# A change to a kernel

A Trainium2 kernel in Tile for eight cores. Each change is traced through the code before it is run; then its result is given, and at the end why.

## The inputs

From the reference program:

~~~python
D_MODEL = 1024
BATCH = 1
SEQ = 1024
DEPTH = 1
CHUNK = 64
D_MIX = D_MODEL
D_POOL = D_MIX // 2
POOL_WINDOWS = (2, 4, 8, 16)
N_POOL_GROUPS = len(POOL_WINDOWS)
POOL_GROUP = D_POOL // N_POOL_GROUPS
D_SGU = D_MIX - D_POOL
SGU_HEADS = 4
SGU_HEAD_DIM = D_SGU // SGU_HEADS
SGU_BLOCK = 128
D_IN = D_POOL + 2 * D_SGU
PEER_HEADS = 8
N_KEYS = 128
N_EXPERTS = N_KEYS * N_KEYS
PEER_TOPK = 16
D_QUERY = 256
D_HALF = D_QUERY // 2
PEER_TOKEN_BLOCK = 128
EPS = 1e-6
kernel_name = "hybrid_pool_sgu_peer_block"
_drawn_inputs = setup_float32
def setup_float32(seed: int = 0) -> dict:
    key = jax.random.key(0)
    ks = jax.random.split(key, 16)
    f32 = jnp.float32
    L, D = DEPTH, D_MODEL
    x = jax.random.normal(ks[0], (BATCH, SEQ, D), f32)
    norm1_g = 1.0 + 0.02 * jax.random.normal(ks[1], (L, D), f32)
    w_in = jax.random.normal(ks[2], (L, D, D_IN), f32) * D ** -0.5
    pool_w = jax.random.normal(ks[3], (L, N_POOL_GROUPS, POOL_GROUP, POOL_GROUP), f32) * POOL_GROUP ** -0.5
    pool_scale = 1.0 + 0.02 * jax.random.normal(ks[4], (L, D_POOL), f32)
    sgu_norm_g = 1.0 + 0.02 * jax.random.normal(ks[5], (L, D_SGU), f32)
    sgu_w = jax.random.normal(ks[6], (L, SGU_HEADS, SGU_BLOCK, SGU_BLOCK), f32) * SGU_BLOCK ** -0.5
    sgu_b = 1.0 + 0.02 * jax.random.normal(ks[7], (L, SGU_HEADS, SGU_BLOCK), f32)
    w_out = jax.random.normal(ks[8], (L, D_MIX, D), f32) * D_MIX ** -0.5
    norm2_g = 1.0 + 0.02 * jax.random.normal(ks[9], (L, D), f32)
    peer_wq = jax.random.normal(ks[10], (L, D, PEER_HEADS * D_QUERY), f32) * D ** -0.5
    peer_keys = jax.random.normal(ks[11], (L, 2, PEER_HEADS, N_KEYS, D_HALF), f32) * D_HALF ** -0.5
    peer_u = jax.random.normal(ks[12], (L, N_EXPERTS, D), f32) * D ** -0.5
    peer_v = jax.random.normal(ks[13], (L, N_EXPERTS, D), f32) * PEER_HEADS ** -0.5
    final_g = 1.0 + 0.02 * jax.random.normal(ks[14], (D,), f32)
    return {"x": x, "norm1_g": norm1_g, "w_in": w_in, "pool_w": pool_w,
            "pool_scale": pool_scale, "sgu_norm_g": sgu_norm_g, "sgu_w": sgu_w,
            "sgu_b": sgu_b, "w_out": w_out, "norm2_g": norm2_g, "peer_wq": peer_wq,
            "peer_keys": peer_keys, "peer_u": peer_u, "peer_v": peer_v,
            "final_g": final_g}
def setup_float32(seed=0):
    import zlib
    import numpy as np
    out = dict(_drawn_inputs(seed))
    spreads = {}
    factors = {'pool_scale': 11.663,
     'sgu_norm_g': 17.765,
     'sgu_b': 16.108,
     'norm2_g': 9.971,
     'final_g': 8.182}
    for name, (base, spread) in spreads.items():
        noise = np.random.default_rng([zlib.crc32(name.encode()), seed]).standard_normal(out[name].shape)
        drawn = base * np.exp(spread * noise) if base else spread * noise
        out[name] = __import__('jax').numpy.asarray(drawn.astype(out[name].dtype))
    for name, factor in factors.items():
        out[name] = (out[name] * factor).astype(out[name].dtype)
    return out
def setup_inputs():
    return {k: jnp.asarray(v).astype(jnp.bfloat16) for k, v in setup_float32(0).items()}
~~~

## The kernel

This version passes the check below. Parts that the changes do not touch are left out, as marked.

~~~python
from contextlib import ExitStack
import numpy as np
import ml_dtypes
import concourse.bass as bass
import concourse.tile as tile
from concourse import mybir
P = 128
ALL = [list(range(8))]
AF = mybir.ActivationFunctionType
OP = mybir.AluOpType
AX = mybir.AxisListType
F32 = mybir.dt.float32
BF = mybir.dt.bfloat16
I32 = mybir.dt.int32
NEG = -3.0e38
WINDOWS = (2, 4, 8, 16)
def input_shard_spec():
    c = ("core_a", "core_b", "hbm")
    return {"peer_wq": (None, None, c), "peer_keys": (None, None, c, None, None)}
def _bands():
    main = np.zeros((8, P, 4, P), np.float32)
    halo = np.zeros((8, 16, 4, 16), np.float32)
    for c in range(8):
        for g, w in enumerate(WINDOWS):
            for t in range(P):
                pos = c * P + t
                n = min(pos + 1, w)
                for s in range(t - n + 1, t + 1):
                    if s >= 0:
# ... lines 30 to 35 left out
def kernel(tc: tile.TileContext, ins: dict, outs: list) -> None:
# ... lines 37 to 46 left out
    iota_i_d = nc.inline_tensor(np.tile(np.arange(P, dtype=np.int32), (P, 1)), name="iotai_c")
    TB, GT = 16, 32
    NS = 40
    ND = P - NS
    T2 = 0
    NU = ND - T2
    DD, XO = NU, NU - 64
    HN = ND - 80
    UB = 12
    iota_e_d = nc.inline_tensor(
        np.tile(np.repeat(np.arange(P, dtype=np.float32), TB), (P, 1)).astype(b16), name="iotae_c")
# ... lines 58 to 66 left out
    ):
# ... lines 68 to 70 left out
        def at(off, shape, dt, name):
            return mem.tile(shape, dt, name=name, offset=off)
        def in_(region, shape, dt, name):
            n = int(np.prod(shape[1:])) * sizes[dt]
            off = cursor[region]
            cursor[region] = off + (n + 31) // 32 * 32
            assert cursor[region] <= limit[region], (region, name)
            return mem.tile(shape, dt, name=name, offset=off)
# ... lines 79 to 83 left out
        def load_w_in(c, k, n, eng=nc.sync):
            eng.dma_start(out=w_in_s[:, c, k:k + n, :], in_=w_in_v[:, c, k:k + n, :])
# ... lines 86 to 128 left out
        EARLY = 4
# ... lines 130 to 135 left out
        def rstd_of(ms, rows, nm, lo=0, eps=1e-6):
            r = in_("G", [P, 1], F32, nm + "_r")
            nc.gpsimd.tensor_scalar(r[lo:lo + rows, :], ms, eps, None, OP.add)
            nc.gpsimd.tensor_tensor(r[lo:lo + rows, :], r[lo:lo + rows, :], mhalf[lo:lo + rows, :], OP.pow)
            return r[lo:lo + rows, :]
        def keep_warm(n):
            for _ in range(n):
                pw = pp.tile([P, 512], F32, name="pw", tag="g")
                nc.tensor.matmul(pw[:], warm[:, 0:P], warm[:], start=True, stop=True)
# ... lines 145 to 149 left out
        pt = pp.tile([P, 1024], BF, name="pt", tag="tr")
# ... lines 151 to 163 left out
        pt = pp.tile([P, 1024], BF, name="pt", tag="tr")
# ... lines 165 to 170 left out
        pt = pp.tile([P, 1024], BF, name="pt", tag="tr")
# ... lines 172 to 177 left out
        pa = pp.tile([P, 512], F32, name="pa", tag="a")
        pv = pp.tile([P, 512], F32, name="pv", tag="b")
        ph = pp.tile([P, 512], F32, name="ph", tag="b")
        pu = pp.tile([P, 512], F32, name="pu", tag="a")
# ... lines 182 to 187 left out
        pt = pp.tile([P, 1024], BF, name="pt", tag="tr")
# ... lines 189 to 202 left out
        pg = pp.tile([P, 512], F32, name="pg", tag="g")
# ... lines 204 to 212 left out
        nc.scalar.activation(a_s[:], pa[:], AF.Copy, scale=r1)
        nc.vector.tensor_scalar(ah_s[:], ph[:], r1h[:], None, OP.mult)
        ug = in_("E1", [P, 512], BF, "ug")
        nc.scalar.activation(ug[:], pu[:], AF.Gelu_apprx_tanh, scale=r1)
        abT = in_("E1", [P, 8, P], BF, "abT")
        pd = pp.tile([P, 512], F32, name="pd", tag="a")
# ... lines 219 to 224 left out
        dT = in_("E1", [P, 512], BF, "dT")
        nc.scalar.copy(dT[:], pd[:])
        py = pp.tile([P, 512], F32, name="py", tag="b")
        for g in range(4):
# ... lines 229 to 233 left out
        uT = pp.tile([P, 1024], BF, name="pt", tag="tr")
# ... lines 235 to 239 left out
        ph0 = pp.tile([P, 512], F32, name="ph0", tag="a")
        ph1 = pp.tile([P, 512], F32, name="ph1", tag="b")
        for n, phn in enumerate((ph0, ph1)):
# ... lines 243 to 248 left out
            if n == 0:
                ms2 = in_("E1", [P, 1], F32, "ms2")
                nc.vector.tensor_scalar(ms2[:], ss2[:, 0:1], 1e-6, None, OP.add)
        r2 = rstd_of(ss2[:, 1:2], P, "n2", eps=ms2[:])
        xb = in_("E1", [P, 1024], BF, "xb")
        xbT = at(104 * 1024, [P, 8, P], BF, "xbT")
        pts = [pp.tile([P, 1024], BF, name="pt", tag=tag) for tag in ("tr", "tr", "g")]
        nc.vector.tensor_scalar(xb[:, 0:512], h_s[:, 0:512], r2, None, OP.mult)
        nc.scalar.activation(xb[:, 512:1024], ph1[:], AF.Copy, scale=r2)
        for pt, ks in ((pts[0], (0, 1, 2)), (pts[1], (5, 6, 7)), (pts[2], (3, 4))):
# ... lines 259 to 267 left out
        xall = at(65536, [P, 8, 8, P], BF, "xall")
        Gsb = [at((96 + 8 * c) * 1024, [P, 8, 16, GT], BF, f"Gs{c}") for c in range(2)]
        Gr = [at((80 + 8 * c) * 1024, [P, 8, 16, GT], BF, f"Gr{c}") for c in range(2)]
        fin = in_("L1", [P, 1024], BF, "fin")
# ... lines 272 to 275 left out
        v_v = v_tab.rearrange("(c i p) d -> c p i d", c=8, p=P)[bass.ds(pid, 1)].rearrange("c p i d -> (c p) i d")
        iota_e = in_("L1", [P, P, TB], BF, "iota_e")
        keysT = in_("G", [P, 2, P], BF, "keysT")
        pt = pp.tile([P, 1024], BF, name="pt", tag="tr")
# ... lines 280 to 283 left out
        for p in range(2):
            pt = pp.tile([P, 1024], BF, name="pt", tag="tr")
            for k in range(8):
                nc.tensor.transpose(pt[:, k * P:(k + 1) * P], wq_s[:, k, p * P:(p + 1) * P], ident[:])
            eng = nc.scalar.copy if p else nc.vector.tensor_copy
            eng(wqT[:, p].rearrange("p k d -> p (k d)"), pt[:])
        wk = at(100 * 1024, [P, 8, 256], BF, "wk")
        for k2 in range(4):
            pk = pp.tile([P, 2, 256], F32, name="pk", tag="a" if k2 % 2 else "b")
            for k in range(2):
                for p in range(2):
                    nc.tensor.matmul(pk[:, k, p * P:(p + 1) * P], wqT[:, p, k2 * 2 + k, :], keysT[:, p, :],
                                     start=True, stop=True)
            eng = nc.scalar.copy if k2 % 2 else nc.vector.tensor_copy
            eng(wk[:, k2 * 2:k2 * 2 + 2, :], pk[:])
        uT_s = at(32 * 1024, [P, 8, 2048], BF, "uT_s")
        def u_transpose(i):
            pt = pp.tile([P, 1024], BF, name="pt", tag="tr")
            for k in range(8):
                nc.tensor.transpose(pt[:, k * P:(k + 1) * P], u_h[i // 8][:, i % 8, k * P:(k + 1) * P], ident[:])
            eng = nc.scalar.copy if i % 3 else nc.vector.tensor_copy
            eng(uT_s[:, :, i * P:(i + 1) * P], pt[:].rearrange("p (k e) -> p k e", e=P))
        for i in range(2):
# ... lines 307 to 317 left out
        def after_exchange(dst):
            nc.gpsimd.tensor_copy(dst, xall[0:1, 0:dst.shape[1], 0, 0:2])
# ... lines 320 to 334 left out
        for q4 in range(4):
            for i in range(2 + q4, min(EARLY, 3 + q4)):
                u_transpose(i)
            pq = pp.tile([P, 512], F32, name="pq", tag="a" if q4 % 2 else "b")
# ... lines 339 to 354 left out
        nc.vector.tensor_scalar(ii[:, :, 0, :], t16[:, :, 0, :].bitcast(I32), 127, 7,
                                OP.bitwise_and, OP.logical_shift_left)
        nc.vector.tensor_scalar(ii[:, :, 1, :], t16[:, :, 1, :].bitcast(I32), 127, None, OP.bitwise_and)
        mx = in_("L1", [P, 8], F32, "mx")
        nc.vector.scalar_tensor_tensor(mx[:], t16[:, :, 0, 0], 1.0, t16[:, :, 1, 0], OP.add, OP.add)
# ... lines 360 to 385 left out
        nc.vector.tensor_scalar(ij[:, 0, :], bb, 7, 127, OP.logical_shift_right, OP.bitwise_and)
        nc.vector.tensor_scalar(ij[:, 1, :], bb, 127, None, OP.bitwise_and)
        nc.vector.tensor_copy(lists[:, 0:2, :], ij[:])
        eg = in_("L1", [P, 8, 16], F32, "eg")
# ... lines 390 to 396 left out
        for lo, hi, sem in ((0, 2, 1), (2, 3, 4)):
            pt = pp.tile([P, 1024], BF, name="pt", tag="tr")
# ... lines 399 to 406 left out
        PZ = {}
        def u_block(b):
            i, hf = b // 2, b % 2
            pz = PZ[b] = pp.tile([P, 512], F32, name="pz", tag="a" if hf else "b")
            for k in range(8):
                nc.tensor.matmul(pz[:, 0:4 * NU], uT_s[:, k, i * P:(i + 1) * P],
                                 xall[:, hf * 4:hf * 4 + 4, k, 0:NU], start=k == 0, stop=k == 7)
        def u_act(b):
            i, hf = b // 2, b % 2
            nc.scalar.activation(act_h[i // 8][:, i % 8, hf * 4:hf * 4 + 4, :],
                                 PZ[b][:, 0:4 * NU].rearrange("p (r t) -> p r t", t=NU), AF.Gelu_apprx_tanh)
# ... lines 418 to 422 left out
        tasks, where = [], {}
        def task(name, eng, cost, deps=(), prio=0.0, fn=None, dma=None, need=None):
            tasks.append((prio, len(tasks), name, eng, cost, tuple(deps), fn, dma, need))
            where[name] = eng
        fin_at, clk = {}, dict(PE=0.0, DVE=0.0, ACT=0.0, POOL=0.0, SP=0.0)
        dma_busy = []
        def dma_end(ready, dur):
            for lo, hi in sorted(dma_busy):
                if ready + dur <= lo:
                    break
                ready = max(ready, hi)
            dma_busy.append((ready, ready + dur))
            return ready + dur
        U1 = 4 * NU * 8 * 0.000515
        VS = (32 - UB) * U1 + 6.0
        ST = 9.2
        NG = NS + T2
        ORDER = list(range(NG))
        TGT = {n: 3.0 + k * (VS + 5.5 * ST - 16.0) / NG for k, n in enumerate(ORDER)}
# ... lines 442 to 445 left out
        ysp = pp.tile([P, 8, 64], F32, name="ysp", tag="tr")
# ... lines 447 to 451 left out
        TMP = (184, 186, 188)
        slots = {"u": [(off, 0.0) for off in (14, 174, 176, 178, 184, 186)], "v": [(off, 0.0) for off in (28, 30, 164, 166, 182, 188)]}
        row, retired = {}, set()
        def take(kind, n):
            slots[kind].sort(key=lambda a: a[1])
            off = slots[kind].pop(0)[0]
            row[kind, n] = (at(off * 1024, [P, 1024], BF, f"{kind}r{n}"), off)
            return row[kind, n][0]
        def release(kind, n, when):
            off = row[kind, n][1]
            if off in TMP and when > VS - 14.0:
                retired.add(off)
            else:
                slots[kind].append((off, when))
        def slot_time(kind):
            def need():
                return min((w for _, w in slots[kind]), default=None)
            return need
        def retire_idle():
            for kind in slots:
                for s in list(slots[kind]):
                    if s[0] in TMP:
                        slots[kind].remove(s)
                        retired.add(s[0])
        def tmp_free():
            return 0.0 if len(retired) == 3 else None
        def fetch_x(k):
            if k < NG:
                n = ORDER[k]
                nc.sync.dma_start(out=xq[k % 4][:].rearrange("(q r) d -> q r d", r=32)[:, 0, :],
                                  in_=xs_d[n + XO:n + XO + 1, :].to_broadcast([4, 1024]))
        def gather(kind, n, tab):
            def fn():
                nc.gpsimd.indirect_dma_start(take(kind, n)[:], None, tab,
                                             bass.IndirectOffsetOnAxis(idx[:, n:n + 1], 0))
            return fn
        by_dve = set()
        def spread(k):
            if k < NG:
                nc.vector.stream_shuffle(xr[k % 2][:].bitcast(F32), xq[k % 4][:].bitcast(F32), [0] * 32)
                fetch_x(k + 4)
        def product(k, n):
            def fn():
                ug, x_n = row["u", n][0], xr[k % 2]
                spread(k + 1)
                if clk["ACT"] > clk["DVE"] + 2.5:
                    by_dve.add(n)
                    nc.vector.scalar_tensor_tensor(ug[:], ug[:], 1.0, x_n[:], OP.mult, OP.mult,
                                                   accum_out=dots[:, n:n + 1])
                    return 1.85
                nc.vector.tensor_tensor(ug[:], ug[:], x_n[:], OP.mult)
            return fn
        def total(n):
            def fn():
                e, ug = slice(n, n + 1), row["u", n][0]
                if n not in by_dve:
                    nc.scalar.activation(ug[:], ug[:], AF.Copy, accum_out=dots[:, e])
                nc.scalar.activation(act_s[:, e], dots[:, e], AF.Gelu_apprx_tanh)
                return 0.15 if n in by_dve else 1.2
            return fn
        def weight(n):
            def fn():
                nc.vector.tensor_tensor(coef[:, n:n + 1], act_s[:, n:n + 1], lT[:, 2, DD + n:DD + n + 1], OP.mult)
            return fn
        def combine(n):
            def fn():
                vr, c = row["v", n][0], n - T2
                for k in range(8):
                    nc.tensor.matmul(ysp[:, k, c:c + 1], vr[:, k * P:(k + 1) * P], coef[:, n:n + 1],
                                     start=True, stop=True)
            return fn
        def make_idx():
            nc.vector.scalar_tensor_tensor(idx[:], lT[:, 0, DD:P], 128.0, lT[:, 1, DD:P], OP.mult, OP.add)
            for k in range(4):
                nc.vector.tensor_copy(xq[k][0:1, 0:2], lT[0:1, 0, 0:2])
                fetch_x(k)
        fin_at["gl"], where["gl"] = 1.7, "SP"
        task("idx", "DVE", 0.4, (), -9.0, make_idx)
        task("x0", "DVE", 0.61, ("idx", "h00"), 1.5, lambda: spread(0))
        for k, n in enumerate(ORDER):
            tg = TGT[n]
            task(f"gu{n}", "POOL", 0.96, ("idx",), tg - 5.0, gather("u", n, u_tab), (0.65, 0.8, 1.5),
                 slot_time("u"))
            prev = (f"tk{ORDER[k - 1]}",) if k else ("x0",)
            task(f"tk{n}", "DVE", 1.23, (f"gu{n}",) + prev, tg, product(k, n))
            task(f"ac{n}", "ACT", 1.2, (f"tk{n}",), tg, total(n))
            task(f"cf{n}", "DVE", 0.07, (f"ac{n}", "gl"), -5.0, weight(n))
            if n >= T2:
                task(f"gv{n}", "POOL", 0.96, ("idx",), tg + 0.5, gather("v", n, v_tab), (0.65, 0.8, 1.5),
                     slot_time("v"))
                task(f"d{n}", "PE", 0.205, (f"cf{n}", f"gv{n}"), 50.0, combine(n))
        def load(dst, src):
            def fn():
                nc.sync.dma_start(out=dst, in_=src)
            return fn
        for k, (nm, dst, src, dur) in enumerate(
                [(f"lv{i}", v_s[:, i:i + 2, :], v_v[:, i:i + 2, :], 1.59) for i in (10, 12, 14)]
                + [("lsel", sel[:].rearrange("p a b -> p (a b)"), sel_d[:, :], 0.8),
                   ("lfg", fg[:], ins["final_g"][:].unsqueeze(0).to_broadcast([P, 1024]), 0.8)]):
            task(nm, "SP", 0.4, (f"tk{ORDER[k + 1]}",), 0.0, load(dst, src), (0.9, dur, 1.5))
        for b in range(UB, 32):
            deps = [f"U{b - 1}"] if b > UB else []
            if b - 4 >= UB:
                deps.append(f"A{b - 4}")
            task(f"U{b}", "PE", U1, deps, 1000.0 + b, lambda b=b: u_block(b))
            task(f"A{b}", "ACT", 0.38, (f"U{b}",), -8.0, lambda b=b: u_act(b))
        AB, Gs, PG = {}, {}, {}
        gfree = [0.0, 0.0]
        def g_time():
            return min(gfree) if gfree else None
        def g_time2():
            return max(gfree) if len(gfree) == 2 else None
        def g_pop():
            gfree.remove(min(gfree))
        def hots(g, part):
            def fn():
                if part == 0:
                    base = 144 if g == 1 else 152
                    AB[g] = (at(base * 1024, [P, P, TB], BF, f"A{g}"),
                             at((base + 4) * 1024, [P, P, TB], BF, f"B{g}"))
                m = min(TB, ND - g * TB)
                src = lT[:, part, g * TB:g * TB + m].unsqueeze(1).to_broadcast([P, P, m])
                if part < 2:
                    nc.vector.tensor_tensor(AB[g][part][:, :, 0:m], iota_e[:, :, 0:m], src, OP.is_equal)
                else:
                    A = AB[g][0]
                    nc.vector.tensor_tensor(A[:, :, 0:m], A[:, :, 0:m], src, OP.mult)
            return fn
        def sums(g, q):
            def fn():
                A, B = AB[g]
                c, o = g // 2, g % 2 * TB
                if o == 0 and q == 0:
                    Gs[c] = Gsb[c] if c < 2 else at(96 * 1024, [P, 8, 16, TB + HN], BF, "Gs2")
                g_pop()
                PG[g, q] = pp.tile([P, 4, P], F32, name="pgm", tag="g")
                for t in range(4):
                    nc.tensor.matmul(PG[g, q][:, t, :], B[:, :, q * 4 + t], A[:, :, q * 4 + t],
                                     start=True, stop=True)
            return fn
        def sums_out(g, q):
            def fn():
                o = g % 2 * TB + q * 4
                nc.scalar.copy(Gs[g // 2][:].rearrange("p s i t -> p (s i) t")[:, :, o:o + 4],
                               PG[g, q][:].rearrange("p t f -> p f t"))
                gfree.append(clk["ACT"] + 1.0)
            return fn
        QS = (4,) * 5 + (HN // 4,)
        G_AT = (3.0, 6.5, 14.0, 21.0, VS + 8.0, VS + 18.0)
        user = {}
        for g in range(6):
            buf = 144 if g == 1 else 152
            wait = [f"so{user[buf]},{q}" for q in range(4)] if buf in user else []
            user[buf] = g
            cost = 0.07 + 1.07 * min(TB, ND - g * TB) / TB
            task(f"h{g}0", "DVE", cost, wait, G_AT[g], hots(g, 0))
            task(f"h{g}1", "DVE", cost, [f"h{g}0"], G_AT[g] + 0.1, hots(g, 1))
            task(f"h{g}2", "DVE", cost, [f"h{g}1", "gl"], G_AT[g] + 0.2, hots(g, 2))
            for q in range(QS[g]):
                deps = [f"h{g}2", f"h{g}1"] + ([f"s{g},{q - 1}"] if q else [])
                if g in (4, 5):
                    deps.append("send0")
                task(f"s{g},{q}", "PE", 0.266, deps, 10.0 + g, sums(g, q), None, g_time)
                task(f"so{g},{q}", "ACT", 0.48, [f"s{g},{q}"], -3.0, sums_out(g, q))
        block = {"cc": cc, "sems": sems}
        def send_gates(c):
            def fn():
                ccn, sem = block["cc"], block["sems"][(2, 3, 0)[c]]
                inc = ccn.remote_dma_broadcast_einops(
                    Gr[c][:].rearrange("p r i t -> p r (i t)"), Gs[c][:].rearrange("p s i t -> p s (i t)"),
                    remote_sem=sem, rearrange="R p S f -> S p R f")
                ccn.wait_inc(sem, inc, acquire=[Gr[c][:]])
            return fn
        for c in range(3):
            deps = [f"so{g},{q}" for g in (2 * c, 2 * c + 1) for q in range(QS[g])]
            if c == 2:
                deps.append("swap")
            task(f"send{c}", "POOL", 0.06, deps, -6.0, send_gates(c), (0.9, 2.92 if c < 2 else 2.2, 0.5))
        late = {}
        def swap():
            cc_stack.close()
            Gr.append(at(32 * 1024, [P, 8, 16, TB + HN], BF, "Gr2"))
            late["Yr"] = [at((48 + 2 * s) * 1024, [P, 1024], BF, f"Yr{s}") for s in range(4)]
            late["Yr"].append(at(56 * 1024, [P, 8, 8 * HN], BF, "Yr4"))
            late["Yr5"] = [at(58 * 1024 + c.start * 2, [P, c.stop - c.start], BF, f"Yr5{n}") for n, c in enumerate(CUT)]
            late["fall"] = at(64 * 1024, [P, 8, 1024], BF, "fall")
            block["cc"] = cc_stack.enter_context(tc.collective(
                replica_groups=ALL, sems=14,
                shared_outs=[late["fall"][:], Gr[2][:]] + [y[:] for y in late["Yr"] + late["Yr5"]]))
            block["sems"] = list(block["cc"].sems)
            retire_idle()
            now = clk["POOL"]
            slots["u"] += [(off, now) for off in (40, 42, 44)]
            slots["v"] += [(46, now)]
        task("swap", "POOL", 0.3, ["A31", "send0", "send1"], -7.0, swap)
        W, Y, YS = {}, {}, {}
        FIRST = (0, 16, 32, 48, 80, 64)
        CUT = (slice(0, 512), slice(512, 768), slice(768, 1024))
        def weigh(s, n):
            def fn():
                m = HN if s == 4 else 16
                if n == 0:
                    W[s] = at((144 + 4 * (s % 2)) * 1024, [P, 16, 8, m], BF, f"W{s}")
                c, o = FIRST[s] // GT, FIRST[s] % GT
                isl = slice(n * 8, (n + 1) * 8)
                nc.vector.tensor_tensor(
                    W[s][:, isl, :, :], act_h[n][:, :, :, FIRST[s]:FIRST[s] + m],
                    Gr[c][:, :, isl, o:o + m].rearrange("p r i t -> p i r t"), OP.mult)
            return fn
        def wrow(s, i):
            return W[s][:, i].rearrange("p r t -> p (r t)")
        def v_block(s, qd):
            def fn():
                if s == 4:
                    if qd == 0:
                        Y[s] = [pp.tile([P, 4, 8 * HN], F32, name=f"yh{n}", tag="ab"[n]) for n in range(2)]
                    for k in (2 * qd, 2 * qd + 1):
                        for i in range(16):
                            nc.tensor.matmul(Y[s][k // 4][:, k % 4, :], v_s[:, i, k * P:(k + 1) * P], wrow(s, i),
                                             start=i == 0, stop=i == 15)
                    return
                if qd == 0:
                    Y[s] = [pp.tile([P, 512], F32, name="y0", tag="a"), pp.tile([P, 512], F32, name="y1", tag="b")]
                if (s, qd) == (5, 6):
                    Y[s].append(pp.tile([P, 512], F32, name="y2", tag="b"))
                if s < 5:
                    work = [(i, n) for i in range(qd * 4, qd * 4 + 4) for n in range(2)]
                else:
                    work = [(i, max(qd // 2 - 1, 0)) for i in
                            (range(qd * 4, qd * 4 + 4) if qd < 4 else range(qd % 2 * 8, qd % 2 * 8 + 8))]
                for i, n in work:
                    sl = CUT[n] if s == 5 else slice(n * 512, (n + 1) * 512)
                    nc.tensor.matmul(Y[s][n][:, 0:sl.stop - sl.start], wrow(s, i), v_s[:, i, sl],
                                     start=i == 0, stop=i == 15)
            return fn
        def y_out(s, n):
            def fn():
                if s == 4:
                    if n == 0:
                        YS[s] = at(186 * 1024, [P, 8, 8, HN], BF, "Ys4")
                    nc.scalar.copy(
                        YS[s][:, :, n * 4:n * 4 + 4, :].rearrange("p r k t -> p k r t"),
                        Y[s][n][:].rearrange("p k (r t) -> p k r t", t=HN))
                    return
                if n == 0:
                    YS[s] = at((186 + 2 * (s % 2)) * 1024, [P, 1024], BF, f"Ys{s}")
                sl = CUT[n] if s == 5 else slice(n * 512, (n + 1) * 512)
                nc.scalar.copy(YS[s][:, sl], Y[s][n][:, 0:sl.stop - sl.start])
            return fn
        def send_y(s, n=None):
            def fn():
                ccn = block["cc"]
                if n is None:
                    dst, src, sem = late["Yr"][s][:], YS[s][:], block["sems"][1 + s]
                else:
                    dst, src = late["Yr5"][n][:], YS[5][:, CUT[n]]
                    sem = block["sems"][(6, 11, 13)[n]]
                how = "R (S a) d -> S (R a) d"
                if s == 4:
                    src, how = src.rearrange("p r k t -> p r (k t)"), "R p S f -> S p R f"
                inc = ccn.remote_dma_broadcast_einops(dst, src, remote_sem=sem, rearrange=how)
                ccn.wait_inc(sem, inc, acquire=[dst])
            return fn
        for s in range(6):
            if True:
                for n in range(2):
                    deps = [f"send{s // 2}", f"A{15 if n == 0 and UB < 16 else 31}" if n or UB < 16 else "A16"]
                    if s >= 2:
                        deps.append(f"V{s - 2},3")
                    else:
                        deps += [f"so1,{q}" for q in range(4)]
                    if n:
                        deps.append(f"w{s}0")
                    task(f"w{s}{n}", "DVE", 0.07 + 0.54 * HN / 16 if s == 4 else 0.61, deps, VS + (s if s < 5 else 4.5) * ST - (12.0 if s == 4 else 7.0) + 3 * n, weigh(s, n))
            for qd in range(8 if s == 5 else 4):
                deps = ["U31" if (s, qd) == (0, 0) else f"V{s},{qd - 1}" if qd else f"V{s - 1},3"]
                if True:
                    deps.append(f"w{s}0")
                    if qd >= 2 or s == 4:
                        deps.append(f"w{s}1")
                if qd == 0 and s >= 2:
                    deps += [f"yo{s - 2},0", f"yo{s - 2},1"]
                task(f"V{s},{qd}", "PE", 32 * 8 * HN * 0.000515 if s == 4 else 1.054 if s == 5 else 2.107, deps, 2000.0 + s * 4 + qd, v_block(s, qd))
            for n in range(2 + s // 5):
                deps = [f"V{s},{3 if s < 4 else n * 2 + 1 if s == 4 else n * 2 + 3}"] + ([f"sy{s - 2}"] if s >= 2 else [])
                task(f"yo{s},{n}", "ACT", 0.3 if s == 4 else 0.48 if s < 5 or n == 0 else 0.27, deps, -4.0 + n * 0.1, y_out(s, n), None, tmp_free)
            if s < 5:
                task(f"sy{s}", "POOL", 0.06, [f"yo{s},0", f"yo{s},1", "swap"], -6.0, send_y(s), (0.9, 0.37 if s == 4 else 0.73, 0.5))
            else:
                for n in range(3):
                    task(f"sy5{n}", "POOL", 0.06, [f"yo5,{n}"], -6.0, send_y(5, n), (0.9, 0.18 if n else 0.37, 0.5))
        F = {}
        ROWS = {0: slice(0, 32), 1: slice(32, 64), 2: slice(64, 128)}
        LAST = slice(64, 96)
        def q_mats(q):
            def fn():
                if q == 2:
                    f0 = pp.tile([P, 1024], BF, name="pt", tag="tr")
                    for k in range(8):
                        nc.tensor.transpose(f0[:, k * P:(k + 1) * P], F["yT"][:, k, :], ident[:])
                    F[q] = (f0[:, 0:512], f0[:, 512:1024])
                    return
                for _ in range(2):
                    g_pop()
                F[q] = tuple(pp.tile([P, 512], F32, name=f"f{n}", tag="g") for n in range(2))
                for e in (2 * q, 2 * q + 1):
                    for n, f in enumerate(F[q]):
                        nc.tensor.matmul(f[:], sel[:, e, :], late["Yr"][e][:, n * 512:(n + 1) * 512],
                                         start=e == 2 * q, stop=e == 2 * q + 1)
            return fn
        def p_split(n):
            def fn():
                if n == 0:
                    F["hi"] = at(156 * 1024, [P, 1024], BF, "h_hi")
                    nc.scalar.copy(F["hi"][:], h_s[:])
                else:
                    F["lo"] = at(158 * 1024, [P, 1024], BF, "h_lo")
                    nc.vector.tensor_tensor(F["lo"][:], h_s[:], F["hi"][:], OP.subtract)
            return fn
        def p_start(n):
            def fn():
                if n == 0:
                    for _ in range(2):
                        g_pop()
                    F[5] = tuple(pp.tile([P, 512], F32, name=f"f{m}", tag="gga"[m])[:, 0:c.stop - c.start]
                                 for m, c in enumerate(CUT))
                for part in ("hi", "lo"):
                    nc.tensor.matmul(F[5][n], ident[:], F[part][:, CUT[n]], start=part == "hi", stop=False)
            return fn
        def p_mats(n):
            def fn():
                nc.tensor.matmul(F[5][n], sel[:, 4, :], late["Yr5"][n][:], start=False, stop=True)
            return fn
        def p_square(n):
            def fn():
                if n == 0:
                    F["fs", 5] = in_("G", [P, 3], F32, "fs5")
                    F["fj", 5] = at(184 * 1024, [P, 1024], BF, "fj5")
                sl = CUT[n]
                nc.scalar.activation(F["fj", 5][LAST, sl], F[5][n][LAST, :], AF.Square, scale=1.0 / 32,
                                     accum_out=F["fs", 5][LAST, n:n + 1])
            return fn
        def p_gain(n):
            def fn():
                if n == 0:
                    F["hg"] = at(152 * 1024, [P, 1024], F32, "hg")
                sl = CUT[n]
                nc.vector.tensor_tensor(F["hg"][LAST, sl], F[5][n][LAST, :], fg[LAST, sl], OP.mult)
            return fn
        def p_scale(n):
            def fn():
                if n == 0:
                    F["fin"] = at(144 * 1024, [P, 1024], BF, "fin5")
                    nc.vector.tensor_scalar(F["fin"][LAST, 0:640], F["hg"][LAST, 0:640], F["r3", 5], None, OP.mult)
                else:
                    nc.scalar.activation(F["fin"][LAST, 640:1024], F["hg"][LAST, 640:1024], AF.Copy,
                                         scale=F["r3", 5])
            return fn
        def p_share():
            sem = block["sems"][12]
            inc = block["cc"].remote_dma_broadcast_einops(
                late["fall"][64:80, :, :], F["fin"][64:80, :], remote_sem=sem, repeat="R p f -> S p R f")
            block["cc"].wait_inc(sem, inc, acquire=[late["fall"][64:80, :, :]])
        def p_store():
            nc.sync.dma_start(out=out[0].rearrange("(r p) d -> p r d", r=8)[64:80, :, :],
                              in_=late["fall"][64:80, :, :])
        def y_turn(part):
            def fn():
                if part == 0:
                    F["yT"] = at(60 * 1024, [P, 8, P], BF, "yT")
                    nc.vector.memset(F["yT"][:], 0.0)
                else:
                    nc.vector.tensor_copy(F["yT"][:, :, ND:P], ysp[:, :, 0:NS])
            return fn
        def y_sum():
            with nc.allow_low_precision("rounded as the other tokens' sums"):
                nc.vector.tensor_reduce(F["yT"][:, :, 80:ND],
                                        late["Yr"][4].rearrange("p r (k t) -> p k t r", t=HN), AX.X, OP.add)
        def q_add(q, n):
            def fn():
                rows, sl = ROWS[q], slice(n * 512, (n + 1) * 512)
                nc.vector.tensor_tensor(h_s[rows, sl], F[q][n][rows, :], h_s[rows, sl], OP.add)
                if q < 2:
                    gfree.append(clk["DVE"] + 0.8)
            return fn
        def q_square(q, n):
            def fn():
                rows, sl = ROWS[q], slice(n * 512, (n + 1) * 512)
                if n == 0:
                    F["fs", q] = in_("G", [P, 2], F32, f"fs{q}")
                    F["fj", q] = at(184 * 1024, [P, 1024], BF, f"fj{q}")
                nc.scalar.activation(F["fj", q][rows, sl], h_s[rows, sl], AF.Square, scale=1.0 / 32,
                                     accum_out=F["fs", q][rows, n:n + 1])
            return fn
        def q_eps(q):
            def fn():
                rows = ROWS.get(q, LAST)
                F["ft", q] = in_("G", [P, 1], F32, f"ft{q}")
                nc.vector.tensor_scalar(F["ft", q][rows, :], F["fs", q][rows, 0:1], 1e-6, None, OP.add)
            return fn
        def p_eps(n):
            def fn():
                if n == 0:
                    F["ft", 5] = in_("G", [P, 1], F32, "ft5")
                nc.gpsimd.tensor_scalar(F["ft", 5][LAST, :], F["fs", 5][LAST, n:n + 1],
                                        F["ft", 5][LAST, :] if n else 1e-6, None, OP.add)
            return fn
        def q_rstd(q):
            def fn():
                rows = ROWS.get(q, LAST)
                n = 2 if q == 5 else 1
                F["r3", q] = rstd_of(F["fs", q][rows, n:n + 1], rows.stop - rows.start, f"nf{q}", lo=rows.start,
                                     eps=F["ft", q][rows, :])
            return fn
        def q_scale(q):
            def fn():
                rows = ROWS[q]
                nc.vector.scalar_tensor_tensor(fin[rows, :], h_s[rows, :], F["r3", q], fg[rows, :],
                                               OP.mult, OP.mult)
            return fn
        PUB = {0: ROWS[0], 1: ROWS[1], 2: slice(80, 96), 3: slice(96, 128)}
        def q_share(q):
            def fn():
                rows, sem = PUB[q], block["sems"][7 + q]
                inc = block["cc"].remote_dma_broadcast_einops(
                    late["fall"][rows, :, :], fin[rows, :], remote_sem=sem, repeat="R p f -> S p R f")
                block["cc"].wait_inc(sem, inc, acquire=[late["fall"][rows, :, :]])
            return fn
        def q_store(q):
            def fn():
                rows = PUB[q]
                eng = nc.scalar if q == 3 else nc.sync
                eng.dma_start(out=out[0].rearrange("(r p) d -> p r d", r=8)[rows, :, :],
                              in_=late["fall"][rows, :, :])
            return fn
        for q in range(3):
            tq = VS + ST * (2 * q + 2 if q < 2 else 4.5) + 4
            if q == 2:
                task("yz", "DVE", 0.6, ["V0,3", "swap"], tq, y_turn(0))
                task("ys", "DVE", 0.65, ["yz", "sy4"], 60.0, y_sum)
                task("yt", "DVE", 0.4, ["yz"] + [f"d{n}" for n in range(T2, NG)], 60.0, y_turn(1))
                task("fm2", "PE", 0.53, ["ys", "yt"], 60.0, q_mats(2))
            else:
                task(f"fm{q}", "PE", 1.06, [f"sy{2 * q}", f"sy{2 * q + 1}"], 60.0, q_mats(q), None, g_time2)
            for n in range(2):
                task(f"fa{q}{n}", "DVE", 0.61, [f"fm{q}"], tq, q_add(q, n))
                task(f"fq{q}{n}", "ACT", 0.62, [f"fa{q}{n}"] + ([f"fq{q}0"] if n else []), tq, q_square(q, n), None,
                     tmp_free)
            task(f"fe{q}", "DVE", 0.08, [f"fq{q}0"], tq, q_eps(q))
            task(f"fr{q}", "POOL", 0.75, [f"fq{q}1", f"fe{q}"], -5.0, q_rstd(q))
            task(f"fo{q}", "DVE", 1.2, [f"fr{q}"], tq, q_scale(q))
            for r in (2, 3) if q == 2 else (q,):
                m = 0.5 if r == 2 else 1.0
                task(f"fb{r}", "POOL", 0.06, [f"fo{q}", "swap" if q else f"gv{NG - 1}"], -5.0, q_share(r),
                     (0.9, 1.46 * m, 0.5))
                task(f"fx{r}", "SP", 0.4, [f"fb{r}"] + (["fx2"] if r == 3 else []), 0.0, q_store(r),
                     (0.9, 1.57 * m, 1.5))
        task("ps0", "ACT", 0.95, ["w50", "w51"] + [f"so5,{q}" for q in range(QS[5])], 500.0, p_split(0))
        task("ps1", "DVE", 1.2, ["ps0"], 500.0, p_split(1))
        for n in range(3):
            task(f"pm{n}", "PE", 0.27 if n else 0.53, ["ps1", "V5,7"] + (["pm0"] if n else []), 60.0 + n,
                 p_start(n), None, None if n else g_time2)
        for n in range(3):
            m = 0.5 if n else 1.0
            task(f"pl{n}", "PE", 0.27 * m, [f"pm{n}", f"sy5{n}"], 59.0, p_mats(n))
            task(f"pq{n}", "ACT", 0.1 + 0.52 * m, [f"pl{n}"], 60.0, p_square(n), None, tmp_free)
            task(f"pg{n}", "DVE", 0.07 + 0.54 * m, [f"pl{n}", f"pq{n}"], 60.0, p_gain(n))
            if n < 2:
                task(f"pe{n}", "POOL", 0.3, [f"pq{n}"] + (["pe0"] if n else []), 0.0, p_eps(n))
        task("pr", "POOL", 0.75, ["pq2", "pe1"], 60.0, q_rstd(5))
        task("po0", "DVE", 0.45, ["pr", "pg0", "pg1", "pg2", "V4,3"], 60.0, p_scale(0))
        task("po1", "ACT", 0.45, ["pr", "po0"], 60.0, p_scale(1))
        task("pb", "POOL", 0.06, ["po0", "po1"], 60.0, p_share, (0.9, 0.73, 1.2))
        task("px", "SP", 0.4, ["pb"], 60.0, p_store, (0.9, 0.8, 1.5))
        left = sorted(tasks)
        while left:
            best = None
            for eng in clk:
                opts = []
                for t in left:
                    if t[3] != eng or any(d not in fin_at for d in t[5]):
                        continue
                    start = clk[eng]
                    for d in t[5]:
                        same = where[d] == eng
                        slack = 0.07 if same else 0.2
                        if eng == "PE" and not same:
                            slack = {"d": 3.0, "s": 2.0, "f": 0.6}.get(t[2][0], 0.3)
                            if t[2][0] == "d" and int(t[2][1:]) >= NG - 8:
                                slack = 1.5
                        start = max(start, fin_at[d] + slack)
                    if t[8]:
                        when = t[8]()
                        if when is None:
                            continue
                        start = max(start, when)
                    opts.append((start, t))
                if opts:
                    lo = min(o[0] for o in opts)
                    pick = next(o for o in opts if o[0] <= lo + 0.08)
                    if best is None or pick[0] < best[0]:
                        best = pick
            assert best, [t[2] for t in left]
            start, t = best
            left.remove(t)
            eng = t[3]
            clk[eng] = start + t[4]
            cost = t[6]()
            if cost:
                clk[eng] = start + cost
            done = clk[eng]
            if t[7]:
                pre, dur, post = t[7]
                done = dma_end(done + pre, dur) + post
            fin_at[t[2]] = done
            if t[2][:2] == "ac":
                release("u", int(t[2][2:]), done)
            if t[2][0] == "d":
                release("v", int(t[2][1:]), done)
        cc_stack.close()
        order_stack.close()
~~~

## The check

Each version is built for the chip and then run in the instruction-level simulator with its race detector on. The run must end, and the outputs must be finite and agree with the reference within bounds. A version can fail by a data race, a semaphore race, a deadlock, NaN or inf, wrong values, a read of memory that it has not written, or a refusal by the build. The simulator fills memory that was never written with NaN and refuses most reads of bytes that still belong to an earlier tile. Tile gives a tile its slot at its first write; tiles of one tag take their slots in the order in which the code first writes them, while other ready work may be reordered; a deadlock over slots is found when the kernel is built.

## Change 1, to the kernel above

~~~diff
--- before.py
+++ after.py
@@ -597,7 +597,7 @@
                 gfree.append(clk["ACT"] + 1.0)
             return fn
         QS = (4,) * 5 + (HN // 4,)
-        G_AT = (3.0, 6.5, 14.0, 21.0, VS + 8.0, VS + 18.0)
+        G_AT = (3.0, 6.5, 14.0, 21.0, VS + 4.0, VS + 12.0)
         user = {}
         for g in range(6):
             buf = 144 if g == 1 else 152
@@ -892,7 +892,7 @@
                 task("yt", "DVE", 0.4, ["yz"] + [f"d{n}" for n in range(T2, NG)], 60.0, y_turn(1))
                 task("fm2", "PE", 0.53, ["ys", "yt"], 60.0, q_mats(2))
             else:
-                task(f"fm{q}", "PE", 1.06, [f"sy{2 * q}", f"sy{2 * q + 1}"], 60.0, q_mats(q), None, g_time2)
+                task(f"fm{q}", "PE", 1.06, [f"sy{2 * q}", f"sy{2 * q + 1}", f"so5,{QS[5] - 1}"], 60.0, q_mats(q), None, g_time2)
             for n in range(2):
                 task(f"fa{q}{n}", "DVE", 0.61, [f"fm{q}"], tq, q_add(q, n))
                 task(f"fq{q}{n}", "ACT", 0.62, [f"fa{q}{n}"] + ([f"fq{q}0"] if n else []), tq, q_square(q, n), None,
@@ -936,7 +936,7 @@
                         same = where[d] == eng
                         slack = 0.07 if same else 0.2
                         if eng == "PE" and not same:
-                            slack = {"d": 3.0, "s": 2.0, "f": 0.6}.get(t[2][0], 0.3)
+                            slack = {"d": 3.0, "s": 1.3, "f": 0.6}.get(t[2][0], 0.3)
                             if t[2][0] == "d" and int(t[2][1:]) >= NG - 8:
                                 slack = 1.5
                         start = max(start, fin_at[d] + slack)
~~~

### Trace

1. The hunks.
 - `G_AT` entries 4 and 5 move from VS+8 and VS+18 to VS+4 and VS+12. They are the priorities of h40..h42 and h50..h52, so the emission place of A4/B4, A5/B5 (152 KiB), Gs2 (96 KiB) and the "g" PSUM tiles may move.
 - `fm{q}` for q = 0, 1 gains the dependency `so5,{QS[5] - 1}`. It touches the order of "g" tiles.
 - The slack for PE tasks whose name starts with "s" goes from 2.0 to 1.3. It changes modelled start times, and so emission order.

2. Numbers. ND = 88, NU = 88, HN = 8, NG = 40. U1 = 4·88·8·0.000515 = 1.45, VS = 20·1.45 + 6 = 35.0. h4 moves from 43 to 39 and h5 from 53 to 47. Neighbours on DVE: w10 is 37.2, w11 40.2, w20 46.4, w21 49.4, and tk is 3 + 1.74k. So h4 now precedes w11, and h5 precedes w21. These are only picks among tasks whose dependencies are emitted; `start` comes from `fin_at`.

3. Does the new name exist? QS = (4,4,4,4,4,2), so the name is `so5,1`. The loop `for q in range(QS[g])` makes so5,0 and so5,1. The name is real; an unknown one would have tripped `assert best`.

4. Does the new edge close a cycle? so5,1 needs s5,1, which needs h52, h51, s5,0 and send0. h50 waits for so4,0..3. send0 needs so0 and so1. None leads to fm, fa, fq or fb. send2 needs so5 and feeds w4 and w5, but fm0 needs only sy0, sy1 and fm1 only sy2, sy3. No cycle.

5. Are "g" slots exhausted? gfree starts with two entries. sums pops one and `sums_out` appends one; `q_mats` pops two, each `q_add` for q < 2 appends one; `p_start` pops two and returns none. If pm0 preceded fm1, fm1 would starve and the assert would fire. pm0 needs V5,7; V5,0 needs w50, which needs send2, hence so5 is done before V5. V3,3 comes before V4 (4.2) and V5 (8.4), about 12.6 before pm0, while yo3 and sy3 take about 3. On a tie at priority 60.0, the index puts fm1 ahead of pm0. Both wait for `len(gfree) == 2`. The order holds with wide room.

6. Can a sums tile take a slot half way through fa0? With fa00 emitted and fa01 not, one entry is free. so5,1 now precedes fm0, and s5,1 follows s5,0 which follows h5 and so4, so no sums remain then. Every "g" tile is emitted after the release of its predecessor was emitted; the slot order is consistent.

7. Earlier h4 and the 152 KiB buffer: A4 is 128·16·2 = 4096 bytes, 152..156, B4 156..160. `wait` for g = 4 is so3,0..3, for g = 5 so4,0..3; those follow the matmuls reading A and B. `ps0` waits for so5,0 and so5,1 before h_hi at 156, and hg at 152 comes later. Closed by those lists.

8. Earlier Gs2: 8·16·24·2 = 6144 bytes, 96..102 KiB, over Gsb[0] (96..104), which send0 reads. Could so4,0 overwrite it before the transfer read it? Both s4 and s5 carry `deps.append("send0")`, so the send is recorded first and the write after it; Tile orders the write after the tile's accessors. The slack 1.3 is an estimate only and carries no wait. The pass over remote source release is the builder's, not printed.

9. send2 may come before or after sy0 on POOL. Semaphores in the second block: send2 uses 0, sy0..4 use 1..5, sy5 6, 11, 13, shares 7..10, pb 12: fourteen distinct. send2 still needs "swap", which appends Gr[2].

10. TMP slots: could retimed releases strand `tmp_free`? swap calls `retire_idle`; a row still held is released later with `when` beyond VS − 14 = 21, so it retires. swap needs A31, after twenty U blocks. Three offsets retire.

11. Retimed clocks may switch some n between the two arms of `product`. Both sum into `dots`, and `total` tests `by_dve`, set when product ran. The ACT arm rounds the product to bf16; values stay close.

12. W tiles at 144 and 148: W0 and W1 wait for so1, W2 for V0,3. Moving h4 ahead of w11 delays V1 only.

13. Weighing: the diff itself changes no operand, shape or semaphore; only the pick order and what the retimed clocks choose (step 11), plus one acyclic edge each for fm0 and fm1. The riskiest access is the earlier Gs2 write over send0's source, closed by the "send0" dependency. The forecast is a pass.

Verdict before the run: it passes the check (chance of passing: 86 in 100).

### Result

The version deadlocked.

~~~text
concourse.bass_interp.DeadlockException: Deadlock detected!
Tile fj2_2551 (needed by I-2552, InstActivation from kernel.py::843) is waiting for a slot of tag 'offset=188416 bytes=2048 bufs=1 align_bytes=32' of pool 'mem' (bufs=1); all of that tag's slots are held by fj5_2537.
If the tiles on a line above must be live at the same time, raise bufs= for their tag or give some of them another tag.
If tiles on the same bytes must be live at the same time, give one of them other bytes, for example with offset= or a larger ring window.
Core 0, ins I-2558, InstTensorScalarPtr from kernel.py::850 deadlocked waiting for instruction I-2552, InstActivation from kernel.py::843 to complete in instruction I-2558
Core 0, ins I-2559, InstActivation from kernel.py::843 deadlocked waiting for instruction I-2552, InstActivation from kernel.py::843 to start in instruction I-2559
Core 0, ins I-2561, InstTensorScalarPtr from kernel.py::138 deadlocked waiting for instruction I-2559, InstActivation from kernel.py::843 to complete in instruction I-2561
Core 0, ins I-2561, InstTensorScalarPtr from kernel.py::138 deadlocked waiting for instruction I-2558, InstTensorScalarPtr from kernel.py::850 to complete in instruction I-2561
Core 0, ins I-2562, InstTensorTensor from kernel.py::139 deadlocked waiting for instruction I-2561, InstTensorScalarPtr from kernel.py::138 to complete in instruction I-2562
Core 0, ins I-2564, InstActivation from kernel.py::791 deadlocked waiting for instruction I-2559, InstActivation from kernel.py::843 to start in instruction I-2564
Core 0, ins I-2565, InstTensorScalarPtr from kernel.py::869 deadlocked waiting for instruction I-2562, InstTensorTensor from kernel.py::139 to complete in instruction I-2565
Core 0, ins I-2565, InstTensorScalarPtr from kernel.py::869 deadlocked waiting for instruction I-2558, InstTensorScalarPtr from kernel.py::850 to start in instruction I-2565
[cut]
~~~

## Trying a fix

The message says that fj2, first written by I-2552 at line 843 (the Square of `q_square`), wants the bytes at 188416 = 184·1024, held by fj5. Both tiles span several tasks: fj5 is written by pq0, pq1 and pq2, fj2 by fq20 and fq21. I-2564, line 791, is a later `p_square` write on ACT, behind I-2559, itself behind I-2552. So the order was pq0, fq20, fq21, then a remaining pq: fj2 waits for fj5's last write, which stands behind it. No dependency orders fq2 against pq; the retimed `G_AT` and slack let them interleave, though which one did cannot be recounted. The message is cut. This repair is to leave no scratch tile open across tasks. One tile per Square also cures the mirrored order and fj0, fj1, without adding order between the paths.

~~~diff
--- before.py
+++ after.py
@@ -787,7 +787,7 @@
                 if n == 0:
                     F["fs", 5] = in_("G", [P, 3], F32, "fs5")
-                    F["fj", 5] = at(184 * 1024, [P, 1024], BF, "fj5")
                 sl = CUT[n]
-                nc.scalar.activation(F["fj", 5][LAST, sl], F[5][n][LAST, :], AF.Square, scale=1.0 / 32,
+                fj = at(184 * 1024, [P, 512], BF, f"fj5{n}")
+                nc.scalar.activation(fj[LAST, 0:sl.stop - sl.start], F[5][n][LAST, :], AF.Square, scale=1.0 / 32,
                                      accum_out=F["fs", 5][LAST, n:n + 1])
             return fn
@@ -840,6 +840,6 @@
                 if n == 0:
                     F["fs", q] = in_("G", [P, 2], F32, f"fs{q}")
-                    F["fj", q] = at(184 * 1024, [P, 1024], BF, f"fj{q}")
-                nc.scalar.activation(F["fj", q][rows, sl], h_s[rows, sl], AF.Square, scale=1.0 / 32,
+                fj = at(184 * 1024, [P, 512], BF, f"fj{q}{n}")
+                nc.scalar.activation(fj[rows, :], h_s[rows, sl], AF.Square, scale=1.0 / 32,
                                      accum_out=F["fs", q][rows, n:n + 1])
             return fn
~~~

Each scratch tile now has exactly one ACT write and no reader, so the next one waits only for an instruction already issued, in any interleaving. The tiles take 1024 bytes inside the old 2048, and widths 512, 256 and 256 fit. `tmp_free` still guards the gathered rows, and the sums stay in fs. The emission order is unchanged, since costs and dependencies are untouched. The remaining risk is another fault in the retimed order that this deadlock hid. Chance of passing: 88 in 100.

The patched version passed the check.

The run confirms that one tile per Square removes the wait; the patched version was not run on a chip. It cures the fault: no first write waits for one behind it. It adds no dependency between tasks and gives up no part of the change. Each scratch tile now waits for the one before it on the same bytes, but all these writes are by ACT, in the order in which they were emitted. The `q_square` hunk was not tested alone. The printed code shows no other place in need of it.

## Why change 1 failed

A slot with `bufs=1`, as the message gives it, is free for the next tile only after every access to the present one, those emitted later included. In the passing kernel the same two lines stood, kept apart by pick order alone; the order itself is not printed. No dependency protected them.

On a chip. The build stops while the instructions are being ordered, so no program exists and nothing reaches a chip.

The trace in hindsight. What step 10 states is true, but it stopped short. It treated `TMP = (184, 186, 188)` only as rows to be retired, ending "Three offsets retire", and never asked which tiles take 184 KiB afterwards. Step 6 checked slot order for tag "g" alone, and step 4 looked for cycles only among task dependencies. Step 13 then counted "only the pick order" as harmless, although these tiles had no other protection. Step 12's "delays V1 only" is also too narrow: `V2,0` depends on `V1,3`, so a delay of V1 can pass to every later V block and to the tasks behind them.

The printed code shows the hazard: two `at(184 * 1024, ...)` lines, with `pq` depending on `pl` and `fq2` on `fa2`. The new `fm` dependency can shift the order too, beside `G_AT` and the slack. The message shows the interleaving; to tell which of the three edits produced it, the list scheduler would have to be run over all tasks. The recounts of VS, U1, HN and the `g` slots in steps 2 and 5 hold.

The patched version keeps the shared offset and gives each tile a single write, so the order of the tasks no longer matters to these tiles.

To carry over. When a change shifts the estimates of a scheduler that emits the code, list every fixed offset shared by tiles of which at least one is read or written in several tasks. Check that something other than an estimate, such as a dependency, keeps another tile's first write from being emitted between that tile's first write and its last access, or give each task its own tile where nothing has to be kept between them.
